# A change to a kernel

A Trainium2 kernel in Tile. Each change is traced through the code before it is run; then its result is given, and at the end why.

## The inputs

From the reference program:

~~~python
D_MODEL = 1024
BATCH = 1
SEQ = 2048
DEPTH = 1
MIX_WIDTH = 2 * D_MODEL
GDN_WIDTH = MIX_WIDTH // 2
MLSTM_WIDTH = MIX_WIDTH - GDN_WIDTH
GDN_HEADS = 8
GDN_DK = GDN_WIDTH // GDN_HEADS
GDN_DV = GDN_WIDTH // GDN_HEADS
MLSTM_HEADS = 8
MLSTM_DV = MLSTM_WIDTH // MLSTM_HEADS
MLSTM_DQK = MLSTM_DV // 2
CONV_K = 5
CHUNK = 64
RMS_EPS = 1e-6
L2_EPS = 1e-6
GDN_IN_SIZES = (GDN_WIDTH, GDN_WIDTH, GDN_WIDTH, GDN_WIDTH, 2 * GDN_HEADS, 2 * GDN_HEADS)
MLSTM_IN_SIZES = (MLSTM_HEADS * MLSTM_DQK, MLSTM_HEADS * MLSTM_DQK, MLSTM_WIDTH, MLSTM_WIDTH, MLSTM_WIDTH, 4 * MLSTM_HEADS)
GDN_IN = sum(GDN_IN_SIZES)
MLSTM_IN = sum(MLSTM_IN_SIZES)
IN_WIDTH = GDN_IN + MLSTM_IN
kernel_name = 'hybrid_gdn_mlstm_bidir_block'
_drawn_inputs = setup_inputs
def setup_inputs(seed: int = 0) -> dict:
    key = jax.random.key(seed)
    ks = jax.random.split(key, 16)
    f32 = jnp.float32
    x = jax.random.normal(ks[0], (BATCH, SEQ, D_MODEL), f32)
    norm_pre_w = 1.0 + 0.02 * jax.random.normal(ks[1], (DEPTH, D_MODEL), f32)
    w_in = jax.random.normal(ks[2], (DEPTH, D_MODEL, IN_WIDTH), f32) * (D_MODEL ** -0.5)
    gdn_conv_w = jax.random.normal(ks[3], (DEPTH, CONV_K, 3 * GDN_WIDTH), f32) * (CONV_K ** -0.5)
    gdn_a_log = jnp.log(jax.random.uniform(ks[4], (DEPTH, 2, GDN_HEADS), f32, 1.0, 16.0))
    dt = jnp.exp(jax.random.uniform(ks[5], (DEPTH, 2, GDN_HEADS), f32, float(np.log(1e-3)), float(np.log(1e-1))))
    gdn_dt_bias = dt + jnp.log(-jnp.expm1(-dt))
    gdn_norm_w = 1.0 + 0.02 * jax.random.normal(ks[6], (DEPTH, GDN_DV), f32)
    mlstm_conv_w = jax.random.normal(ks[7], (DEPTH, CONV_K, 2 * MLSTM_HEADS * MLSTM_DQK), f32) * (CONV_K ** -0.5)
    i_bias = 0.1 * jax.random.normal(ks[8], (DEPTH, 2, MLSTM_HEADS), f32)
    f_bias = jnp.linspace(3.0, 6.0, MLSTM_HEADS, dtype=f32) + 0.1 * jax.random.normal(ks[9], (DEPTH, 2, MLSTM_HEADS), f32)
    mlstm_gate_bias = jnp.concatenate([i_bias, f_bias], axis=1)
    mlstm_norm_w = 1.0 + 0.02 * jax.random.normal(ks[10], (DEPTH, MLSTM_WIDTH), f32)
    w_out = jax.random.normal(ks[11], (DEPTH, MIX_WIDTH, D_MODEL), f32) * (MIX_WIDTH ** -0.5)
    norm_post_w = 1.0 + 0.02 * jax.random.normal(ks[12], (DEPTH, D_MODEL), f32)
    return {'x': x, 'norm_pre_w': norm_pre_w, 'w_in': w_in, 'gdn_conv_w': gdn_conv_w,
            'gdn_a_log': gdn_a_log, 'gdn_dt_bias': gdn_dt_bias, 'gdn_norm_w': gdn_norm_w,
            'mlstm_conv_w': mlstm_conv_w, 'mlstm_gate_bias': mlstm_gate_bias, 'mlstm_norm_w': mlstm_norm_w,
            'w_out': w_out, 'norm_post_w': norm_post_w}
def setup_inputs(seed=0):
    import zlib
    import numpy as np
    out = dict(_drawn_inputs(seed))
    spreads = {}
    factors = {}
    for name, (base, spread) in spreads.items():
        noise = np.random.default_rng([zlib.crc32(name.encode()), seed]).standard_normal(out[name].shape)
        drawn = base * np.exp(spread * noise) if base else spread * noise
        out[name] = jnp.asarray(drawn.astype(out[name].dtype))
    for name, factor in factors.items():
        out[name] = (out[name] * factor).astype(out[name].dtype)
    return out
~~~

## The kernel

This version passes the check below. Parts that the changes do not touch are left out, as marked.

~~~python
from contextlib import ExitStack
import concourse.bass as bass
import concourse.tile as tile
from concourse import mybir
from concourse.masks import make_identity
from concourse._compat import with_exitstack
F32 = mybir.dt.float32
F32R = mybir.dt.float32r
AF = mybir.ActivationFunctionType
ALU = mybir.AluOpType
PSUM = bass.MemoryType.PSUM
DRAM = bass.MemoryType.DRAM
P = 128
TB = 512
# ... lines 15 to 37 left out
):
    nc = tc.nc
    S, D = x.shape[1], x.shape[2]
    H = D // P
    KC = D // P
    NC = S // P
    NB = S // TB
    CB = TB // P
    U = 2 * H
    GW = H * P
    M0 = 4 * GW + 4 * H
    QW = H * 64
    x2, out2, win, wout = x[0], out[0], w_in[0], w_out[0]
    const = ctx.enter_context(tc.tile_pool(name="const", bufs=1, reuse_waits="tile"))
# ... lines 52 to 65 stand in the diff
    acc_d = dram.tile([P, NC, D], F32, name="acc_d")
    ident = const.tile([P, P], F32, name="ident")
    make_identity(nc, ident)
    half = const.tile([P, CB], F32, name="half")
    nc.gpsimd.memset(half, 0.5)
    mhalf = const.tile([P, CB], F32, name="mhalf")
    nc.gpsimd.memset(mhalf, -0.5)
    npre = const.tile([P, KC], F32, name="npre")
# ... lines 74 to 79 left out
    def cvec(name, src, n):
        t = const.tile([P, n], F32, name=name)
        nc.sync.dma_start(out=t, in_=src.partition_broadcast(P))
# ... lines 83 to 99 left out
    def run(gen):
        for _ in gen:
            pass
    def lead(fill):
        for _ in range(6 * KC):
# ... lines 105 to 108 left out
    def weave(side, fill, n_side, n_fill, extra=iter(()), every=1):
        i = at = 0
        for share in side:
            i += 1
            share = share or 1
            at += share
            for _ in range(n_fill * at // n_side - n_fill * (at - share) // n_side):
                next(fill, None)
            if i % every == 0:
                next(extra, None)
        run(extra)
    def finish_block(pool, ps, tag, o, so, b, zslot, eps_col, gain):
# ... lines 121 to 132 left out
        nc.gpsimd.tensor_tensor(
            out=o, in0=o, in1=rs.unsqueeze(2).broadcast_to([P, CB, P]), op=ALU.mult
        )
        def rest():
            pt = ps.tile([P, TB], F32, tag=tag, name="pt")
# ... lines 138 to 150 left out
    with ExitStack() as p1:
        hpool = p1.enter_context(tc.tile_pool(name="hpool", bufs=1, reuse_waits="tile"))
        wpool = p1.enter_context(tc.tile_pool(name="wpool", bufs=4, reuse_waits="tile"))
        ps_a = p1.enter_context(tc.tile_pool(name="ps_a", bufs=3, space=PSUM, reuse_waits="tile"))
        ps_t = p1.enter_context(tc.tile_pool(name="ps_t", bufs=2, space=PSUM, reuse_waits="tile"))
        hh, hl = [], []
        for b in range(NB):
            hh.append(hpool.tile([P, KC, TB], F32R, name=f"hh{b}"))
            hl.append(hpool.tile([P, KC, TB], F32R, name=f"hl{b}"))
# ... lines 160 to 191 stand in the diff
            order += [[(i * GW + h * P, P)] for i in (1, 0, 2)]
        order += [[(3 * GW + h * P, P)] for h in range(NZ, H)]
        for i in range(H // 2):
            order += [[(M0 + QW + i * P, P)], [(M0 + 2 * QW + 2 * i * P, P)]]
            order += [[(M0 + i * P, P)], [(M0 + 2 * QW + (2 * i + 1) * P, P)]]
# ... lines 197 to 206 stand in the diff
        later = []
        def flush():
            now = later[:]
            later.clear()
# ... lines 211 to 216 stand in the diff
                for i, (l, r) in enumerate(((wh, hh), (wh, hl), (wl, hh))):
                    nc.tensor.matmul(
                        ps, l[:, k % KH, :], r[b][:, k, :],
                        start=(k == 0 and i == 0), stop=(k == KC - 1 and i == 2),
                    )
                    yield
            flush()
            return ps
        gdn = p1.enter_context(ExitStack())
        c1 = gdn.enter_context(tc.tile_pool(name="c1", bufs=1, reuse_waits="tile"))
        nG = c1.tile([P, U, NC], F32, name="nG")
        sc = c1.tile([P, U, NC], F32, name="sc")
# ... lines 229 to 232 left out
        def gdn_z(h, pool, bufs):
            w = take_w(3 * GW + h * P)
            for b in range(NB):
                ps = yield from project(w, b)
                zt = pool.tile([P, TB], F32, tag="tk", name="zt", bufs=bufs)
                nc.scalar.activation(out=zt, in_=ps, func=AF.Silu)
                nc.sync.dma_start(out=zg_d[h][:, b * TB : (b + 1) * TB], in_=zt)
        def gates(go, gs, psg):
# ... lines 241 to 257 left out
            ga = gs.enter_context(tc.tile_pool(name="ga", bufs=1, reuse_waits="tile"))
# ... lines 259 to 273 left out
            Y = ga.tile([P, 3 * U, NC], F32, name="Y")
# ... lines 275 to 365 left out
            for q in range(NB):
                for d, rhs in ((0, ident), (1, anti)):
# ... lines 368 to 386 left out
                    wait.append((mr, q, d))
                    if len(wait) > 1:
                        columns(*wait.pop(0))
            yield KC
            columns(*wait.pop(0))
# ... lines 392 to 422 left out
        with ExitStack() as st_:
            zpool = st_.enter_context(tc.tile_pool(name="zpool", bufs=1, reuse_waits="tile"))
            rstack = st_.enter_context(ExitStack())
            rp = rstack.enter_context(tc.tile_pool(name="rp", bufs=1, side="right", reuse_waits="tile"))
            grow = rp.tile([2 * NG, S], F32, name="grow")
            fill = chain([gdn_z(h, zpool, 3) for h in range(NZ)])
            with ExitStack() as xs_:
                xp = xs_.enter_context(tc.tile_pool(name="xp", bufs=2, reuse_waits="tile"))
                ps_x = xs_.enter_context(tc.tile_pool(name="ps_x", bufs=3, space=PSUM, reuse_waits="tile"))
                for src, n, dst in ((gdn_conv_w, n_gct, gcw), (mlstm_conv_w, n_mct, mcw)):
                    raw = xp.tile([5 * n, P], F32, tag="cwr", name="cwr")
                    nc.sync.dma_start(out=raw, in_=src[0].rearrange("k (t p) -> (k t) p", p=P))
                    pt = ps_t.tile([P, TB], F32, tag="tr", name="pt")
                    nc.tensor.transpose(pt[:, : 5 * n], raw, ident[: 5 * n, : 5 * n])
                    nc.vector.tensor_copy(out=dst, in_=pt[:, : 5 * n])
                for b in range(NB):
                    xs = []
                    for i in range(CB):
# ... lines 441 to 448 left out
                        )
                        rs = xp.tile([P, 1], F32, tag=f"rs{i}", name="rs")
                        nc.gpsimd.tensor_tensor(out=rs, in0=ss, in1=mhalf[:, 0:1], op=ALU.pow)
                        nc.vector.tensor_scalar(
                            out=xt, in0=xt, scalar1=rs, scalar2=None, op0=ALU.mult
# ... lines 454 to 459 stand in the diff
                        for i in range(CB):
                            nc.tensor.transpose(
                                pt[:, i * P : (i + 1) * P], xs[i][:, k * P : (k + 1) * P], ident
                            )
                        nc.scalar.activation(
                            out=hh[b][:, k, :], in_=pt, func=AF.Copy, scale=npre[:, k : k + 1]
                        )
                        nc.vector.scalar_tensor_tensor(
                            out=hl[b][:, k, :], in0=pt, scalar=npre[:, k : k + 1],
                            in1=hh[b][:, k, :].bitcast(F32), op0=ALU.mult, op1=ALU.subtract,
                        )
                    ps = ps_a.tile([P, TB], F32, tag="acc", name="acc")
                    for k, part in [(0, 0), (0, 1)] + [(k, i) for k in range(1, KC) for i in (1, 0)]:
                        n, h_ = (2 * NG, hh) if part == 0 else (NG, hl)
                        nc.tensor.matmul(
                            ps[:n], wg[k // KH][0][:, k % KH, :n], h_[b][:, k, :],
                            start=(k + part == 0), stop=(k == KC - 1 and part == 0),
                        )
                    nc.scalar.copy(out=grow[:, b * TB : (b + 1) * TB], in_=ps[: 2 * NG, :])
                    for _ in range(3 * KC + (b == NB - 1)):
                        next(fill, None)
# ... lines 481 to 488 left out
        def conv_tile(pool, c0, cw, n_ct, ct, place, consume):
# ... lines 490 to 504 left out
            for b in range(NB):
                ps = yield from project(w, b)
                raw = pool.tile([P, TB + 4], F32, tag="raw", name="raw", bufs=3)
# ... lines 508 to 528 left out
        def bcol(t, u, cs, w=P):
            return t[:, u, cs].unsqueeze(2).broadcast_to([P, cs.stop - cs.start, w])
        PB = CB
        gps = gdn.enter_context(ExitStack())
        ps_k = gps.enter_context(tc.tile_pool(name="ps_k", bufs=3, space=PSUM, reuse_waits="tile"))
        with tc.tile_pool(name="cpool", bufs=2, reuse_waits="tile") as cpool:
            def new_acc(b):
                return cpool.tile([P, TB], F32, tag="acc", name="cacc")
            def gdn_k(h):
                def consume(so, b):
                    cs = slice(b * CB, (b + 1) * CB)
# ... lines 540 to 554 left out
                    tk = cpool.tile([P, CB, P], F32, tag="tk", name="tk", bufs=3)
# ... lines 556 to 558 left out
            def gdn_q(h):
                kqs = {}
                dg = cpool.tile([P, 32, 2 * NC], F32, tag="dg", name="dg", bufs=1)
                def place(b):
                    kq = cpool.tile([P, 2, TB], F32, tag="kq", name="kq")
# ... lines 564 to 569 left out
                def consume(so, b):
                    kq = kqs.pop(b)
                    cs = slice(b * CB, (b + 1) * CB)
                    nc.sync.dma_start(
                        out=kv_d[h][:, cs, 3, :], in_=so.rearrange("p (c i) -> p c i", i=P)
                    )
                    pt = transposed(so)
                    e = ssq[:, h, cs]
                    sumsq(cpool, pt, e)
# ... lines 579 to 582 left out
                    for d in range(2):
                        u = d * H + h
                        e = cpool.tile([P, CB, P], F32, tag=f"E{d}", name="E")
# ... lines 586 to 589 left out
                        nc.gpsimd.tensor_tensor(out=e, in0=e, in1=bcol(nG, u, cs), op=ALU.add)
                        nc.gpsimd.affine_select(
                            out=e, in_=e, compare_op=ALU.is_ge, fill=NEG, base=0,
                            pattern=[[0, CB], [1 if d == 0 else -1, P]],
                            channel_multiplier=-1 if d == 0 else 1,
                        )
# ... lines 596 to 602 stand in the diff
                        c = b * CB + i
                        ts_ = slice(i * P, (i + 1) * P)
                        pk = ps_k.tile([P, 2, P], F32, tag="kk", name="pk")
                        nc.tensor.matmul(pk, kq[:, 1, ts_], kq[:, :, ts_], start=True, stop=True)
# ... lines 607 to 624 stand in the diff
                yield from conv_tile(cpool, h * P, gcw, n_gct, h, place, consume)
            def gdn_v(h):
                def consume(so, b):
                    cs = slice(b * CB, (b + 1) * CB)
                    pt = transposed(so)
                    tk = cpool.tile([P, CB, P], F32, tag="tk", name="tk", bufs=3)
                    nc.vector.tensor_tensor(out=tk, in0=pt, in1=bcol(nk, h, cs), op=ALU.mult)
                    nc.sync.dma_start(out=kv_d[h][:, cs, 2, :], in_=tk)
                yield from conv_tile(cpool, 2 * GW + h * P, gcw, n_gct, 2 * H + h, new_acc, consume)
            def gdn_head(h):
                yield from gdn_k(h)
                yield from gdn_q(h)
                yield from gdn_v(h)
            for h in range(H):
                run(gdn_head(h))
            flush()
        gdn.close()
        def macc(b):
            return mpool.tile([P, TB], F32, tag="acc", name="cacc")
        def m_k(i):
            def consume(so, b):
                cs = slice(b * CB, (b + 1) * CB)
                pt = transposed(so)
                nc.sync.dma_start(
                    out=mkq_d[i].rearrange("j p c s i -> (j p) c s i")[:, cs, 0, :],
                    in_=so.rearrange("p (c i) -> p c i", i=P),
# ... lines 651 to 657 stand in the diff
                            in1=bcol(wkc, d * H + h, cs, 64), op=ALU.mult,
                        )
                    nc.sync.dma_start(
                        out=mwv_d[h][:, cs, 0:P], in_=tk.rearrange("p c d k -> p c (d k)")
                    )
            yield from conv_tile(mpool, M0 + QW + i * P, mcw, n_mct, H // 2 + i, macc, consume)
# ... lines 664 to 683 stand in the diff
                pt = transposed(vt)
                tk = mpool.tile([P, CB, P + 1], F32, tag="raw", name="tv", bufs=3)
                nc.gpsimd.memset(tk[:, :, P : P + 1], 1.0)
                nc.vector.tensor_copy(out=tk[:, :, 0:P], in_=pt)
                nc.sync.dma_start(
                    out=mwv_d[h][:, b * CB : (b + 1) * CB, P : 2 * P + 1], in_=tk
                )
            w = take_w(M0 + 2 * QW + h * P)
            for b in range(NB):
                ps = yield from project(w, b)
                vt = mpool.tile([P, TB], F32, tag="acc", name="vt")
                nc.scalar.copy(out=vt, in_=ps)
                later.append(lambda vt=vt, b=b: consume(vt, b))
        def m_oz(h):
            sg = []
            w = take_w(M0 + 2 * QW + GW + h * P)
            for b in range(NB):
                ps = yield from project(w, b)
                sg.append(mpool.tile([P, TB], F32, tag="sg", name="sg", bufs=NB))
                nc.scalar.activation(out=sg[b], in_=ps, func=AF.Sigmoid)
            w = take_w(M0 + 2 * QW + 2 * GW + h * P)
            for b in range(NB):
                ps = yield from project(w, b)
                zt = mpool.tile([P, TB], F32, tag="zt", name="zt")
                nc.scalar.activation(out=zt, in_=ps, func=AF.Silu)
# ... lines 709 to 713 left out
        def diag_inverse(h):
            a = inv.tile([P, 32, 32], F32, tag="A", name="dg", bufs=1)
            nc.sync.dma_start(out=a, in_=dg_d[h])
            m = inv.tile([P, 32, 32], F32, tag="M", name="dw", bufs=1)
            nc.vector.transpose(out=flat(m), in_=flat(a))
            L = inv.tile([P, 32, 32], F32, tag="A", name="dl", bufs=1)
            nc.vector.tensor_tensor(out=L, in0=m, in1=m.rearrange("p a b -> p b a"), op=ALU.add)
            M = inv.tile([P, 32, 32], F32, tag="M", name="dm", bufs=1)
            Mf = flat(M)
            nc.vector.memset(Mf, 0.0)
            nc.vector.memset(Mf[:, ::33], 1.0)
            tmp = inv.tile([P, 16 * 16], F32, tag="tmp", name="tmp", bufs=1)
            yield
            for j in range(31):
                n, m_ = 31 - j, j + 1
                tv = tmp[:, : n * m_].rearrange("p (n m) -> p n m", m=m_)
                nc.vector.tensor_tensor(
                    out=tv, in0=L[:, j, j + 1 : 32].unsqueeze(2).broadcast_to([P, n, m_]),
                    in1=M[:, j : j + 1, 0:m_].broadcast_to([P, n, m_]), op=ALU.mult,
                )
                nc.vector.tensor_tensor(
                    out=M[:, j + 1 : 32, 0:m_], in0=M[:, j + 1 : 32, 0:m_], in1=tv,
                    op=ALU.subtract,
                )
                if j % 3 == 2:
                    yield
            S = inv.tile([P, 32, 32], F32, tag="A", name="ds", bufs=1)
            nc.scalar.activation(out=flat(S), in_=Mf, func=AF.Copy, scale=mfb[:, 0:1])
            nc.vector.scalar_tensor_tensor(
                out=S, in0=M.rearrange("p a b -> p b a"), scalar=mfb[:, 1:2], in1=S,
                op0=ALU.mult, op1=ALU.add,
            )
            inverted.append(S)
        def place_inverse():
            S = inverted.pop()
            nc.vector.transpose(out=flat(ZD), in_=flat(S))
# ... lines 750 to 831 stand in the diff
                        nc.tensor.matmul(ps[d][:, 0], kv[d][:, 0, :], st[d], start=True, stop=True)
                    for d, (u, c) in enumerate(us):
                        r[d] = sp.tile([P, P], F32, tag=f"r{d}", name="r", bufs=1)
                        nc.vector.scalar_tensor_tensor(
                            out=r[d], in0=ps[d][:, 0], scalar=neG[:, u, c : c + 1],
                            in1=kv[d][:, 2, :], op0=ALU.mult, op1=ALU.add,
                        )
                    yield SHARES[0]
                for d in range(2):
                    nc.tensor.matmul(ps[d][:, 1], uq[d][:, 1, :], r[d], start=True, stop=True)
                w = []
                for d, (u, c) in enumerate(us):
                    w.append(sp.tile([P, 2, P], F32, tag=f"w{d}", name="w", bufs=1))
                    tc_ = tail[:, u, c : c + 1]
                    if t < NC - 1 and d == 0:
                        nc.vector.tensor_scalar(
                            out=w[d][:, 1], in0=ps[d][:, 1], scalar1=tc_, scalar2=None, op0=ALU.mult
                        )
                    elif t < NC - 1:
                        nc.scalar.activation(
                            out=w[d][:, 1], in_=ps[d][:, 1], func=AF.Copy, scale=tc_
                        )
                for d in range(2):
                    if d == 0:
                        nc.scalar.copy(out=w[d][:, 0], in_=ps[d][:, 1])
# ... lines 857 to 864 left out
                for d, (u, c) in enumerate(us):
                    if t < NC - 1:
                        sn.append(sp.tile([P, P], F32, tag=f"S{d}", name="sn"))
# ... lines 868 to 878 left out
                st = sn
                while ready and ready[0][0] <= h * NC + t:
                    ready.pop(0)[1]()
                for d, c in enumerate(cs):
                    b = c // CB
                    if b not in ob:
                        ob[b] = sp.tile([P, CB, P], F32, tag="ob", name="ob", bufs=max(NB + 1, 4))
                        so[b] = sp.tile([P, CB], F32, tag="so", name="so", bufs=max(NB + 1, 4))
# ... lines 887 to 895 left out
                    else:
# ... lines 897 to 899 left out
                        nc.vector.tensor_tensor(out=oc, in0=oc, in1=po[:, d, 1], op=ALU.subtract)
                        junk = sp.tile([P, P], F32, tag="junk", name="junk", bufs=1)
                        nc.scalar.activation(
                            out=junk, in_=oc, func=AF.Square, accum_out=so[b][:, c % CB : c % CB + 1]
                        )
                    if left[b] == 0:
                        rest = finish_block(
                            sp, ps_t, "tr", ob[b], so[b], b, h,
                            ssq[:, h, b * CB : (b + 1) * CB], gnw,
                        )
                        ready.append((h * NC + t + 2, rest))
                yield SHARES[2]
            done.extend(ready)
        MC = 4
        with ExitStack() as st_:
            inv = st_.enter_context(tc.tile_pool(name="inv", bufs=1, reuse_waits="tile"))
            ps_m = st_.enter_context(tc.tile_pool(name="ps_m", bufs=3, space=PSUM, reuse_waits="tile"))
            mpool = st_.enter_context(tc.tile_pool(name="mpool", bufs=2, reuse_waits="tile"))
            AX = inv.tile([P, NC, 64], F32, name="AX")
            nc.gpsimd.memset(AX, 0.0)
            AXn = inv.tile([P, 2 * NC, 32], F32, name="AXn")
            ZD = inv.tile([P, 32, 2 * NC], F32, name="ZD")
            mfb = inv.tile([P, 2], F32, name="mfb")
            nc.vector.tensor_reduce(
                out=mfb, in_=ident.rearrange("p (b d c) -> p d b c", d=2, c=NC),
# ... lines 925 to 951 stand in the diff
            lp = st_.enter_context(tc.tile_pool(name="lp", bufs=4, side="right", reuse_waits="tile"))
            sp = st_.enter_context(tc.tile_pool(name="sp", bufs=2, reuse_waits="tile"))
            ps_s = st_.enter_context(tc.tile_pool(name="ps_s", bufs=2, space=PSUM, reuse_waits="tile"))
            ps_o = st_.enter_context(tc.tile_pool(name="ps_o", bufs=1, space=PSUM, reuse_waits="tile"))
            mpool = st_.enter_context(tc.tile_pool(name="npool", bufs=2, reuse_waits="tile"))
            fill = chain([m_oz(h) for h in range(H)])
            with tc.manual_schedule(engines={mybir.EngineType.PE}):
                lead(fill)
                weave(
                    chain([scan(h) for h in range(H)]), fill,
                    H * (sum(SHARES) * NC - SHARES[0]), (2 * H * NB * 3 - 6 - TAIL) * KC,
                )
                run(fill)
                flush()
                for _, f in done:
                    f()
                done.clear()
    with ExitStack() as p2:
        VW = P + 1
        DW = min(512, D)
        ND = D // DW
        NA = min(N_AHEAD, NC)
        wo = p2.enter_context(tc.tile_pool(name="wo", bufs=1, side="right", reuse_waits="tile"))
        cp = p2.enter_context(tc.tile_pool(name="cp", bufs=2, side="right", reuse_waits="tile"))
        def load_wo(pool, e, engines):
            a = pool.tile([P, D], F32R, name=f"woh{e}")
            b_ = pool.tile([P, D], F32R, name=f"wol{e}")
            for n in range(ND):
                ns = slice(n * DW, (n + 1) * DW)
                raw = cp.tile([P, DW], F32, tag="wr", name="wr", bufs=4)
# ... lines 982 to 987 left out
        def load_cat(pool, c, g):
            ch = pool.tile([P, H, P], F32R, tag=f"ch{g}", name="ch")
            cl = pool.tile([P, H, P], F32R, tag=f"cl{g}", name="cl")
            raw = cp.tile([P, H, P], F32, tag="ct", name="ct", bufs=1)
# ... lines 992 to 996 left out
        def product(po, parts, n, g, first, last):
            ch, cl = parts
            ns = slice(n * DW, (n + 1) * DW)
            for i in range(H):
                wh, wl = wos[g * H + i]
                for j, (l, r) in enumerate(((ch, wh), (ch, wl), (cl, wh))):
                    nc.tensor.matmul(
                        po, l[:, i, :], r[:, ns],
                        start=(first and i == 0 and j == 0), stop=(last and i == H - 1 and j == 2),
                    )
                    yield
        def ahead(ps):
# ... lines 1009 to 1011 left out
            for c in range(NA):
                nxt = load_cat(cp, c + 1, 0) if c + 1 < NA else None
                for n in range(ND):
                    po = ps.tile([P, DW], F32, tag="po", name="po")
                    yield from product(po, parts, n, 0, True, True)
                    a = cp.tile([P, DW], F32, tag="acc", name="acc")
                    nc.scalar.copy(out=a, in_=po)
                    nc.sync.dma_start(out=acc_d[:, c, n * DW : (n + 1) * DW], in_=a)
                parts = nxt
        with ExitStack() as st_:
            ms = st_.enter_context(tc.tile_pool(name="ms", bufs=2, reuse_waits="tile"))
            ps_m = st_.enter_context(tc.tile_pool(name="ps_m", bufs=1, space=PSUM, reuse_waits="tile"))
            ps_c = st_.enter_context(tc.tile_pool(name="ps_c", bufs=1, space=PSUM, reuse_waits="tile"))
            ps_q = st_.enter_context(tc.tile_pool(name="ps_q", bufs=2, space=PSUM, reuse_waits="tile"))
            ps_n = st_.enter_context(tc.tile_pool(name="ps_n", bufs=2, space=PSUM, reuse_waits="tile"))
            ps_o = st_.enter_context(tc.tile_pool(name="ps_o", bufs=2, space=PSUM, reuse_waits="tile"))
            Cs = [ms.tile([P, NC, 2, VW], F32, name=f"C{i}", bufs=1) for i in range(2)]
            for C in Cs:
                nc.vector.memset(C[0:64, 0, 0, :], 0.0)
# ... lines 1031 to 1036 stand in the diff
                def load(b):
                    wvs[h, b] = ms.tile([P, CB, P + VW], F32, tag="wv", name="wv", bufs=6)
                    nc.sync.dma_start(out=wvs[h, b], in_=mwv_d[h][:, b * CB : (b + 1) * CB, :])
                if h == 0:
                    for b in range(NB):
                        load(b)
                for t in range(NC):
# ... lines 1044 to 1059 left out
                            op0=ALU.mult, op1=ALU.add,
                        )
                    if t > 0:
                        nc.scalar.copy(out=C[64:128, t - 1, 1, :], in_=pc[64:128])
                    yield
            def weights(h, c):
# ... lines 1066 to 1076 stand in the diff
                        t = ms.tile([P, CB, P], F32, tag=f"rb{d}", name="rb")
                        nc.sync.dma_start(
                            out=t.rearrange("p c i -> p (c i)"),
                            in_=rv_d[d * H + h, bs].partition_broadcast(P),
                        )
                        nc.gpsimd.affine_select(
                            out=t, in_=t, compare_op=ALU.is_ge, fill=NEG, base=0,
# ... lines 1084 to 1086 left out
                        rb.append(t)
                    blk[h, b] = (kq, qe, rb)
                kq, qe, rb = blk[h, b]
                i = c % CB
                pq = ps_q.tile([P, P], F32, tag="pq", name="pq")
                nc.tensor.matmul(pq, kq[:, i, 0, :], kq[:, i, 1, :], start=True, stop=True)
                E = ms.tile([P, 2, P], F32, tag="E", name="E")
# ... lines 1094 to 1098 left out
                W = ms.tile([P, 2, P], F32, tag="W", name="W")
                nc.vector.scalar_tensor_tensor(
                    out=W, in0=E, scalar=0.125, in1=pq.unsqueeze(1).broadcast_to([P, 2, P]),
# ... lines 1102 to 1104 left out
            def core():
                items = [(h, NC - 1 - i) for h in range(H) for i in range(NC)]
                ready = []
# ... lines 1108 to 1110 left out
                for k, (h, c) in enumerate(items):
# ... lines 1112 to 1126 left out
                    if c % CB == CB - 1:
                        o = ms.tile([P, CB, P], F32, tag="o", name="o", bufs=3)
                        so = ms.tile([P, CB], F32, tag="so", name="so", bufs=3)
                    i = c % CB
                    qe, v = blk[h, b][1], wvs[h, b][:, i, P:]
# ... lines 1132 to 1158 left out
            fill = ahead(ps_o)
# ... lines 1160 to 1174 left out
        def finish_chunk(c, pos):
            cs = slice(c * P, (c + 1) * P)
# ... lines 1177 to 1190 left out
            for n in range(ND):
                ns = slice(n * DW, (n + 1) * DW)
# ... lines 1193 to 1232 left out
def kernel(**inputs):
# ... lines 1234 to 1240 left out
    for name in _INS:
        a = _np.ascontiguousarray(inputs[name])
        arrays[f"in_{name}_dram"] = a
        args.append(nc.dram_tensor(f"in_{name}_dram", a.shape, _mybir.dt.from_np(a.dtype), kind="ExternalInput").ap())
    dt = _mybir.dt.from_np(_np.dtype("float32"))
    args.append(nc.dram_tensor("out_0_dram", inputs["x"].shape, dt, kind="ExternalOutput").ap())
# ... lines 1247 to 1250 left out
~~~

## The check

Each version is built for the chip and then run in the instruction-level simulator with its race detector on. The run must end, and the outputs must be finite and agree with the reference within bounds. A version can fail by a data race, a semaphore race, a deadlock, NaN or inf, wrong values, a read of memory that it has not written, or a refusal by the build. The simulator fills memory that was never written with NaN and refuses most reads of bytes that still belong to an earlier tile. Tile gives a tile its slot at its first write; tiles of one tag take their slots in the order in which the code first writes them, while other ready work may be reordered; a deadlock over slots is found when the kernel is built. The race detector takes semaphore waits and drains, with what follows from them, as order. Queue order serves between TensorE's matmuls and transposes, except in the row-tile case below; on another engine it does not order a compute instruction's write after an earlier compute instruction's read, whatever the distance. It also counts as data races, when nothing orders them, two engines on one PSUM bank and 32-partition quadrant, reads included; two matmuls from different row tiles of one tiling mode into one bank and quadrant; and two Pool instructions in which different Q7 cores both read or both write the same 16 partitions, the cores being counted from each operand's start partition. A wait on an engine's compute instruction covers its earlier compute instructions. Most reads of SBUF or PSUM bytes last written under another tensor's name are refused, padding included.

## Change 1, to the kernel above

~~~diff
--- before.py
+++ after.py
@@ -52,14 +52,13 @@
     cstack = ctx.enter_context(ExitStack())
     cols = cstack.enter_context(tc.tile_pool(name="cols", bufs=1, reuse_waits="tile"))
     dram = ctx.enter_context(tc.tile_pool(name="dram", bufs=1, space=DRAM))
-    uq_d = [dram.tile([P, 2, NC, 2, P], F32, name=f"uq_d{h}") for h in range(H)]
+    uq_d = [dram.tile([P, 2, 2, NC, P], F32, name=f"uq_d{h}") for h in range(H)]
     kv_d = [dram.tile([P, NC, 4, P], F32, name=f"kv_d{h}") for h in range(H)]
     dg_d = [dram.tile([P, 32, 2 * NC], F32, name=f"dg_d{h}") for h in range(H)]
     zg_d = [dram.tile([P, S], F32, name=f"zg_d{h}") for h in range(2 * H)]
     cat_d = dram.tile([P, NC, 2 * H, P], F32, name="cat_d")
     grow_d = dram.tile([U, S], F32, name="grow_d")
     mkq_d = [dram.tile([2, 64, NC, 2, P], F32, name=f"mkq_d{i}") for i in range(H // 2)]
-    mqe_d = [dram.tile([2, 2, 64, S], F32, name=f"mqe_d{i}") for i in range(H // 2)]
     mwv_d = [dram.tile([P, NC, 2 * P + 1], F32, name=f"mwv_d{h}") for h in range(H)]
     rv_d = dram.tile([U, S], F32, name="rv_d")
     in_d = dram.tile([U, S], F32, name="in_d")
@@ -160,32 +159,6 @@
         NZ = H // 2
         KH = max(1, KC // 2)
         KR = max(1, KC // 4)
-        def load_w(segs):
-            halves = []
-            for k0 in range(0, KC, KH):
-                wh = wpool.tile([P, KH, P], F32R, tag="wh", name="wh")
-                n = sum(w for _, w in segs)
-                wl = wpool.tile([P, KH, P], F32R, tag="wl", name="wl") if n == P else None
-                for j0 in range(0, KH, KR):
-                    raw = wpool.tile([P, KR, P], F32, tag="wr", name="wr", bufs=2)
-                    o = 0
-                    for c0, w in segs:
-                        nc.sync.dma_start(
-                            out=raw[:, :, o : o + w],
-                            in_=win[(k0 + j0) * P : (k0 + j0 + KR) * P, c0 : c0 + w].rearrange(
-                                "(k p) c -> p k c", p=P
-                            ),
-                        )
-                        o += w
-                    js = slice(j0, j0 + KR)
-                    hi = wh[:, js, :n]
-                    lo = wl[:, js] if n == P else wh[:, js, n : 2 * n]
-                    nc.scalar.copy(out=hi, in_=raw[:, :, :n])
-                    nc.gpsimd.tensor_tensor(
-                        out=lo, in0=raw[:, :, :n], in1=hi.bitcast(F32), op=ALU.subtract
-                    )
-                halves.append((wh, wl))
-            return halves
         order = [[(4 * GW, 4 * H), (M0 + 2 * QW + 3 * GW, 4 * H)]]
         order += [[(3 * GW + h * P, P)] for h in range(NZ)]
         for h in range(H):
@@ -197,10 +170,46 @@
         for h in range(H):
             order += [[(M0 + 2 * QW + i * GW + h * P, P)] for i in (1, 2)]
         ready = []
+        def weights_in():
+            for segs in order:
+                halves = []
+                n = sum(w for _, w in segs)
+                for k0 in range(0, KC, KR):
+                    raw = wpool.tile([P, KR, P], F32, tag="wr", name="wr", bufs=2)
+                    o = 0
+                    for c0, w in segs:
+                        nc.sync.dma_start(
+                            out=raw[:, :, o : o + w],
+                            in_=win[k0 * P : (k0 + KR) * P, c0 : c0 + w].rearrange(
+                                "(k p) c -> p k c", p=P
+                            ),
+                        )
+                        o += w
+                    yield
+                    j0 = k0 % KH
+                    if j0 == 0:
+                        wh = wpool.tile([P, KH, P], F32R, tag="wh", name="wh")
+                        wl = (
+                            wpool.tile([P, KH, P], F32R, tag="wl", name="wl") if n == P else None
+                        )
+                        halves.append((wh, wl))
+                    js = slice(j0, j0 + KR)
+                    hi = wh[:, js, :n]
+                    lo = wl[:, js] if n == P else wh[:, js, n : 2 * n]
+                    nc.scalar.copy(out=hi, in_=raw[:, :, :n])
+                    nc.gpsimd.tensor_tensor(
+                        out=lo, in0=raw[:, :, :n], in1=hi.bitcast(F32), op=ALU.subtract
+                    )
+                    if k0 + KR == KC:
+                        ready.append((segs[0][0], halves))
+                    yield
+        incoming = weights_in()
+        def trickle():
+            next(incoming, None)
+            next(incoming, None)
         def take_w(c0):
-            while len(ready) < 2 and order:
-                segs = order.pop(0)
-                ready.append((segs[0][0], load_w(segs)))
+            while not ready:
+                trickle()
             at, w = ready.pop(0)
             assert at == c0
             return w
@@ -211,6 +220,7 @@
             for f in now:
                 f()
         def project(w, b):
+            trickle()
             ps = ps_a.tile([P, TB], F32, tag="acc", name="acc")
             for k in range(KC):
                 wh, wl = w[k // KH]
@@ -454,6 +464,9 @@
                         )
                         xs.append(xt)
                     if b == 0:
+                        next(incoming)
+                        while len(ready) < 2:
+                            trickle()
                         wg = take_w(4 * GW)
                     for k in range(KC):
                         pt = (ps_t, ps_x)[k % 2].tile([P, TB], F32, tag="tr", name="pt")
@@ -596,7 +609,7 @@
                         nc.scalar.activation(out=e, in_=e, func=AF.Exp)
                         E.append(e)
                     T2 = [
-                        cpool.tile([P, PB, 2, P], F32, tag="T2", name="T2", bufs=3)
+                        cpool.tile([P, 2, PB, P], F32, tag="T2", name="T2", bufs=3)
                         for _ in range(2)
                     ]
                     for i in range(PB):
@@ -607,18 +620,18 @@
                         for d in range(2):
                             u = d * H + h
                             nc.vector.scalar_tensor_tensor(
-                                out=T2[d][:, i], in0=pk, scalar=sc[:, u, c : c + 1],
+                                out=T2[d][:, :, i], in0=pk, scalar=sc[:, u, c : c + 1],
                                 in1=E[d][:, i].unsqueeze(1).broadcast_to([P, 2, P]),
                                 op0=ALU.mult, op1=ALU.mult,
                             )
                     for d in range(2):
-                        nc.sync.dma_start(out=uq_d[h][:, d, cs], in_=T2[d])
+                        nc.sync.dma_start(out=uq_d[h][:, d, :, cs], in_=T2[d])
                         at = d * NC + b * CB
                         for q in range(4):
                             qs = slice(q * 32, (q + 1) * 32)
                             nc.gpsimd.tensor_copy(
                                 out=dg[qs, :, at : at + CB],
-                                in_=T2[d][qs, :, 1, qs].rearrange("p c i -> p i c"),
+                                in_=T2[d][qs, 1, :, qs].rearrange("p c i -> p i c"),
                             )
                     if b == NB - 1:
                         nc.sync.dma_start(out=dg_d[h], in_=dg)
@@ -651,7 +664,7 @@
                 )
                 for j in range(2):
                     h, hs = 2 * i + j, slice(j * 64, (j + 1) * 64)
-                    tk = mpool.tile([P, CB, 2, 64], F32, tag="tk", name="tk", bufs=3)
+                    tk = mpool.tile([P, CB, 2, 64], F32, tag="tk", name="tk")
                     for d in range(2):
                         nc.vector.tensor_tensor(
                             out=tk[:, :, d, :], in0=pt[:, :, hs],
@@ -664,20 +677,10 @@
         def m_q(i):
             def consume(so, b):
                 cs = slice(b * CB, (b + 1) * CB)
-                bs = slice(b * TB, (b + 1) * TB)
                 nc.sync.dma_start(
                     out=mkq_d[i].rearrange("j p c s i -> (j p) c s i")[:, cs, 1, :],
                     in_=so.rearrange("p (c i) -> p c i", i=P),
                 )
-                for d in range(2):
-                    ib = mpool.tile([P, TB], F32, tag="ib", name="ib", bufs=3)
-                    u = d * H + 2 * i
-                    nc.sync.dma_start(
-                        out=ib,
-                        in_=in_d[u : u + 2, bs].unsqueeze(1).broadcast_to([2, 64, TB]),
-                    )
-                    nc.gpsimd.tensor_tensor(out=ib, in0=ib, in1=so, op=ALU.mult)
-                    nc.sync.dma_start(out=mqe_d[i][:, d, :, bs], in_=ib)
             yield from conv_tile(mpool, M0 + i * P, mcw, n_mct, i, macc, consume)
         def m_v(h):
             def consume(vt, b):
@@ -750,82 +753,126 @@
             nc.vector.transpose(
                 out=AXn.rearrange("p u x -> p x u"), in_=S.rearrange("p a b -> p b a")
             )
+        def place_ax():
             for b in range(4):
                 bs, at = slice(b * 32, (b + 1) * 32), b % 2 * 32
                 u = b // 2 * NC
                 nc.scalar.copy(out=AX[bs, :, at : at + 32], in_=AXn[bs, u : u + NC, :])
-        def merge(h):
-            def mm(o_, l, r):
-                nc.tensor.matmul(o_, l, r, start=True, stop=True)
-            for q in range(0, NC, MC):
-                qs = slice(q, q + MC)
-                Z = inv.tile([P, 2, MC, P], F32, tag="Z", name="Z", bufs=2)
-                nc.sync.dma_start(out=Z, in_=uq_d[h][:, :, qs, 1, :])
+        def mm(o_, l, r):
+            nc.tensor.matmul(o_, l, r, start=True, stop=True)
+        class Merge:
+            def __init__(self, s):
+                self.h, q = s // (NC // MC), s % (NC // MC) * MC
+                self.q, self.qs = q, slice(q, q + MC)
+                self.Z = inv.tile([P, 2, MC, P], F32, tag="Z", name="Z", bufs=4)
+                nc.sync.dma_start(out=self.Z, in_=uq_d[self.h][:, :, 1, self.qs, :])
+            def diagonal(self):
+                q = self.q
                 for b in range(4):
                     bs = slice(b * 32, (b + 1) * 32)
-                    for d in range(2):
-                        nc.gpsimd.tensor_copy(
-                            out=Z[bs, d, :, bs],
-                            in_=ZD[bs, :, d * NC + q : d * NC + q + MC].rearrange("p x c -> p c x"),
-                        )
-                F, B = Z[:, 0], Z[:, 1]
-                A, X, Y = AX[:, qs], AXn[:, qs], AXn[:, NC + q : NC + q + MC]
+                    nc.gpsimd.tensor_copy(
+                        out=self.Z[bs, :, :, bs],
+                        in_=ZD[bs].rearrange("p x (d c) -> p d c x", d=2)[:, :, self.qs],
+                    )
+            def first(self):
+                F, B, q = self.Z[:, 0], self.Z[:, 1], self.q
+                X, Y = AXn[:, self.qs], AXn[:, NC + q : NC + q + MC]
                 pv = ps_m.tile([P, MC, 32], F32, tag="mg", name="pv")
                 for c in range(MC):
                     mm(pv[32:64, c], F[0:32, c, 32:64], X[0:32, c])
                     mm(pv[0:32, c], B[32:64, c, 0:32], Y[32:64, c])
                     mm(pv[96:128, c], F[64:96, c, 96:128], X[64:96, c])
                     mm(pv[64:96, c], B[96:128, c, 64:96], Y[96:128, c])
-                yield
-                VV = inv.tile([P, MC, 32], F32, tag="VV", name="VV", bufs=1)
-                nc.scalar.mul(out=VV, in_=pv, mul=-1.0)
-                p1_ = ps_m.tile([P, 2, MC, 32], F32, tag="mg", name="p1_")
+                self.VV = inv.tile([P, MC, 32], F32, tag="VV", name="VV", bufs=1)
+                nc.scalar.mul(out=self.VV, in_=pv, mul=-1.0)
+            def second(self):
+                F, B, A, VV = self.Z[:, 0], self.Z[:, 1], AX[:, self.qs], self.VV
+                px = ps_m.tile([P, 2, MC, 32], F32, tag="mg", name="p12")
                 for c in range(MC):
-                    mm(p1_[0:32, 0, c], VV[32:64, c], F[32:64, c, 32:64])
-                    mm(p1_[32:64, 0, c], VV[0:32, c], B[0:32, c, 0:32])
-                    mm(p1_[64:96, 0, c], VV[96:128, c], F[96:128, c, 96:128])
-                    mm(p1_[96:128, 0, c], VV[64:96, c], B[64:96, c, 64:96])
-                p2_ = ps_m.tile([P, MC, 32], F32, tag="mg", name="p2_")
+                    mm(px[0:32, 0, c], VV[32:64, c], F[32:64, c, 32:64])
+                    mm(px[32:64, 0, c], VV[0:32, c], B[0:32, c, 0:32])
+                    mm(px[64:96, 0, c], VV[96:128, c], F[96:128, c, 96:128])
+                    mm(px[96:128, 0, c], VV[64:96, c], B[64:96, c, 64:96])
                 for c in range(MC):
-                    mm(p2_[32:64, c], F[32:64, c, 32:64], VV[32:64, c])
-                    mm(p2_[64:96, c], B[64:96, c, 64:96], VV[64:96, c])
-                nc.vector.tensor_copy(out=A[32:64, :, 0:32], in_=p2_[32:64])
-                nc.vector.tensor_copy(out=A[64:96, :, 32:64], in_=p2_[64:96])
-                nc.scalar.copy(out=F[0:32, :, 32:64], in_=p1_[0:32, 0])
-                nc.scalar.copy(out=B[32:64, :, 0:32], in_=p1_[32:64, 0])
-                nc.scalar.copy(out=F[64:96, :, 96:128], in_=p1_[64:96, 0])
-                nc.scalar.copy(out=B[96:128, :, 64:96], in_=p1_[96:128, 0])
-                yield
+                    mm(px[32:64, 1, c], F[32:64, c, 32:64], VV[32:64, c])
+                    mm(px[64:96, 1, c], B[64:96, c, 64:96], VV[64:96, c])
+                nc.vector.tensor_copy(out=A[32:64, :, 0:32], in_=px[32:64, 1])
+                nc.vector.tensor_copy(out=A[64:96, :, 32:64], in_=px[64:96, 1])
+                nc.scalar.copy(out=F[0:32, :, 32:64], in_=px[0:32, 0])
+                nc.scalar.copy(out=B[32:64, :, 0:32], in_=px[32:64, 0])
+                nc.scalar.copy(out=F[64:96, :, 96:128], in_=px[64:96, 0])
+                nc.scalar.copy(out=B[96:128, :, 64:96], in_=px[96:128, 0])
+            def third(self):
+                F, B, A = self.Z[:, 0], self.Z[:, 1], AX[:, self.qs]
                 pv = ps_m.tile([P, MC, 64], F32, tag="mg", name="pv2")
                 for c in range(MC):
                     mm(pv[64:128, c], F[0:64, c, 64:128], A[0:64, c])
                     mm(pv[0:64, c], B[64:128, c, 0:64], A[64:128, c])
-                yield
-                V2 = inv.tile([P, MC, 64], F32, tag="V2", name="V2", bufs=1)
-                nc.scalar.mul(out=V2, in_=pv, mul=-1.0)
+                self.V2 = inv.tile([P, MC, 64], F32, tag="V2", name="V2", bufs=1)
+                nc.scalar.mul(out=self.V2, in_=pv, mul=-1.0)
+            def fourth(self):
+                F, B, V2 = self.Z[:, 0], self.Z[:, 1], self.V2
                 px = ps_m.tile([P, MC, 64], F32, tag="mg", name="px")
                 for c in range(MC):
                     mm(px[0:64, c], V2[64:128, c], F[64:128, c, 64:128])
                     mm(px[64:128, c], V2[0:64, c], B[0:64, c, 0:64])
                 nc.scalar.copy(out=F[0:64, :, 64:128], in_=px[0:64])
                 nc.scalar.copy(out=B[64:128, :, 0:64], in_=px[64:128])
-                nc.sync.dma_start(out=uq_d[h][:, :, qs, 1, :], in_=Z)
+                nc.sync.dma_start(out=uq_d[self.h][:, :, 1, self.qs, :], in_=self.Z)
+        def merges():
+            per = NC // MC
+            N = H * per
+            ms = {}
+            def at(s, part):
+                if 0 <= s < N:
+                    getattr(ms[s], part)()
+            ms[0] = Merge(0)
+            run(diag_inverse(0))
+            place_inverse()
+            at(0, "diagonal")
+            place_ax()
+            yield
+            side = iter(())
+            for s in range(N + 1):
+                if s % per == 0 and s // per + 1 < H:
+                    side = diag_inverse(s // per + 1)
+                at(s - 1, "third")
+                if s % per == 0 and 0 < s < N:
+                    place_ax()
+                at(s, "first")
+                if s + 1 < N:
+                    ms[s + 1] = Merge(s + 1)
+                if (s + 1) % per == 0 and s + 1 < N:
+                    run(side)
+                    place_inverse()
+                next(side, None)
+                next(side, None)
+                yield
+                at(s - 1, "fourth")
+                ms.pop(s - 1, None)
+                at(s, "second")
+                at(s + 1, "diagonal")
+                next(side, None)
+                next(side, None)
                 yield
         done = []
         LEAD = 240
         def scan(h):
             ob, so, left, ready = {}, {}, {}, done[:]
             done.clear()
-            st = [None, None]
+            st, pair = [None, None], [None, None]
             for t in range(NC):
-                cs, kv, uq, ps = (t, NC - 1 - t), [], [], []
+                cs, kv, ps = (t, NC - 1 - t), [], []
                 us = [(d * H + h, c) for d, c in enumerate(cs)]
                 for d, c in enumerate(cs):
                     kv.append(lp.tile([P, 4, P], F32, tag="kv", name="kv"))
                     nc.sync.dma_start(out=kv[d], in_=kv_d[h][:, c])
-                    uq.append(lp.tile([P, 2, P], F32, tag="uq", name="uq"))
-                    nc.sync.dma_start(out=uq[d], in_=uq_d[h][:, d, c])
+                    if t % 2 == 0:
+                        c0 = c - c % 2
+                        pair[d] = lp.tile([P, 2, 2, P], F32, tag="uq", name="uq")
+                        nc.sync.dma_start(out=pair[d], in_=uq_d[h][:, d, :, c0 : c0 + 2])
                     ps.append(ps_s.tile([P, 3, P], F32, tag="st", name="ps"))
+                uq = [pair[d][:, :, c % 2] for d, c in enumerate(cs)]
                 r = [kv[d][:, 2, :] for d in range(2)]
                 if t > 0:
                     for d in range(2):
@@ -925,27 +972,21 @@
                 axis=mybir.AxisListType.XY, op=ALU.add,
             )
             fill = chain(
-                [gdn_z(h, mpool, 3) for h in range(NZ, H)]
+                [gdn_z(h, mpool, 2) for h in range(NZ, H)]
                 + [
                     g_ for i in range(H // 2)
                     for g_ in (m_k(i), m_v(2 * i), m_q(i), m_v(2 * i + 1))
                 ]
             )
-            ns = 4 * NC // MC
+            ns = 2 * (H * NC // MC + 1)
             n = ((H - NZ + 2 * H) * NB * 3) * KC - LEAD
             with tc.manual_schedule(engines={mybir.EngineType.PE}):
                 inverted = []
-                run(diag_inverse(0))
-                place_inverse()
+                side = merges()
+                next(side)
                 for _ in range(LEAD):
                     next(fill, None)
-                for h in range(H):
-                    weave(
-                        merge(h), fill, ns, n * (h + 1) // H - n * h // H,
-                        diag_inverse(h + 1) if h + 1 < H else iter(()),
-                    )
-                    if inverted:
-                        place_inverse()
+                weave(side, fill, ns, n)
                 run(fill)
                 flush()
         with ExitStack() as st_:
@@ -1031,6 +1072,9 @@
                 nc.vector.memset(C[64:128, NC - 1, 1, :], 0.0)
                 nc.gpsimd.memset(C[0:64, :, 1, :], 0.0)
                 nc.gpsimd.memset(C[64:128, :, 0, :], 0.0)
+            kqs = [ms.tile([P, CB, 2, P], F32, name=f"kq{i}", bufs=1) for i in range(2)]
+            for kq in kqs:
+                nc.gpsimd.memset(kq[64:128, :, 0, :], 0.0)
             wvs, blk = {}, {}
             def states(h):
                 C = Cs[h % 2]
@@ -1066,11 +1110,18 @@
                 b = c // CB
                 if c % CB == CB - 1:
                     bs = slice(b * TB, (b + 1) * TB)
-                    kq = ms.tile([64, CB, 2, P], F32, tag="kq", name="kq")
-                    nc.sync.dma_start(out=kq, in_=mkq_d[h // 2][h % 2][:, b * CB : (b + 1) * CB])
+                    kq = kqs[(h * NB + b) % 2]
+                    src = mkq_d[h // 2][h % 2][:, b * CB : (b + 1) * CB]
+                    nc.sync.dma_start(out=kq[0:64], in_=src)
+                    nc.sync.dma_start(out=kq[64:128, :, 1, :], in_=src[:, :, 1, :])
                     qe = ms.tile([P, TB], F32, tag="qe", name="qe")
                     nc.sync.dma_start(
-                        out=qe, in_=mqe_d[h // 2][h % 2].rearrange("d p n -> (d p) n")[:, bs]
+                        out=qe,
+                        in_=in_d[h : h + H + 1 : H, bs].unsqueeze(1).broadcast_to([2, 64, TB]),
+                    )
+                    nc.gpsimd.tensor_tensor(
+                        out=qe.rearrange("p (c i) -> p c i", i=P),
+                        in0=qe.rearrange("p (c i) -> p c i", i=P), in1=kq[:, :, 1, :], op=ALU.mult,
                     )
                     rb = []
                     for d in range(2):
~~~

### Trace

1. Hunks in order, with H=8, KC=8, NC=16, NB=4, KH=4, KR=2, MC=4.
- `uq_d` becomes `[P, d, s, c, i]`; `mqe_d` is dropped.
- `load_w` is removed.
- Generator `weights_in`, `trickle`, new `take_w`: tags `wr` (2), `wh`, `wl` (4).
- `project` calls `trickle()`.
- At `b == 0`, `incoming` is primed until two weights are ready.
- `T2` becomes `[P, 2, PB, P]`.
- Its writer, its store and the `dg` copy follow that layout.
- `tk` in `mpool` goes from 3 to 2 buffers.
- `m_q` loses `ib` and the `mqe_d` store.
- `merge` becomes class `Merge` and `merges`: `Z` has 4 buffers, PSUM tiles `p1_` and `p2_` become one `px` of tag `mg`, `place_ax` is split off; `scan` loads `uq` in pairs.
- `gdn_z` gets 2 buffers; one `weave` with `ns`.
- Two fixed `kqs` tiles with a memset.
- `weights` loads `kq` on 128 partitions and forms `qe` on Pool.

2. Weight stream. A weight has 4 chunks and two yields per chunk. `next(incoming)` issues the DMA of W0 chunk 0; each `trickle` then converts one chunk and issues the next DMA. Eight trickles give `ready = [W0, W1]`. In `gdn_z`, four `project` calls on W1 convert the four chunks of W2, so W2 is ready at the next `take_w`. The body of `conv_tile` is partly left out; its printed loop also makes four `project` calls.
Can `wh` deadlock? W(n+1) half 0 takes the slot of W(n-1) half 0, whose matmuls all precede it in the code. The exception is W2, which needs the slot of W0, read by the gate matmuls up to `b = 3`. Those need `hh`, `hl`, W0 and an `acc` slot, and the `acc` tiles between them need only W1. This region lies outside `manual_schedule`, so the W2 conversion can be held back without a cycle. For W0, `n = 64`, and only `raw[:, :, :n]` is read, which the two DMAs fill.

3. Layout. `T2[d][:, :, i]` is `[P, 2, P]`, the shape of `pk`. The store `uq_d[h][:, d, :, cs]` is `[P, 2, 4, P]`, the shape of `T2[d]`. `T2[d][qs, 1, :, qs]` picks the same s=1 blocks as `[qs, :, 1, qs]`. `Merge` loads and stores `[:, :, 1, qs, :]`, shape `[P, 2, MC, P]`. All four agree.

4. Order in `merges`, per=4, N=32. `Merge(0)`, `diag_inverse(0)`, `place_inverse`, `diagonal(0)` and `place_ax` come first.
- s=0: `first(0)`, `Merge(1)`, then `second(0)`, `diagonal(1)`.
- s=3: `first(3)` reads `AXn` before `place_inverse` rewrites it. `diagonal(3)` read `ZD` at s=2, and `diagonal(4)` follows the rewrite.
- s=4: `third(3)` reads `AX[:, 12:16]`, then `place_ax` loads head 1, then `second(4)` writes `A`.
- s=32: only `third(31)` and `fourth(31)` run.

`diag_inverse` yields 1 + 10 times; the twelfth `next` at s=2 appends `S`, so `inverted.pop()` at s=3 finds it. The loop yields 2 × 33 = 66 times and `ns = 2 * (32 + 1) = 66`. At most three `Z` tiles are live against 4 slots. `VV` is read in `second(s)` before `first(s+1)` writes the next one, and `V2` is read in `fourth(s-1)` before `third(s)`. The Pool copy in `diagonal` has `[32, 2, 4, 32]` on both sides, both starting at partition `b * 32`.

5. PSUM in `first`, `third`, `fourth`. In `first`, quadrant 1 is written only from rows 0:32, quadrant 0 from rows 32:64, quadrant 3 from 64:96, quadrant 2 from 96:128: one row tile per quadrant. In `third` and `fourth`, partitions 64:128 come from rows 0:64 and partitions 0:64 from rows 64:128. Each quadrant again has a single writer tile.

6. PSUM in `second`. `px = ps_m.tile([P, 2, MC, 32], ...)` is 256 fp32, 1 KiB per partition, so both halves lie in one 2 KiB bank. The row tile follows from the operands' start partition and the column tile from the output's. All matmuls here are 32 × 32 tiles.
- `mm(px[32:64, 0, c], VV[0:32, c], B[0:32, c, 0:32])`: row tile 0, quadrant 1.
- `mm(px[32:64, 1, c], F[32:64, c, 32:64], VV[32:64, c])`: row tile 32, quadrant 1.
- `mm(px[64:96, 0, c], VV[96:128, c], ...)`: row tile 96, quadrant 2.
- `mm(px[64:96, 1, c], B[64:96, c, 64:96], VV[64:96, c])`: row tile 64, quadrant 2.

Does anything order the second loop after the first? Tile gives these two TensorE loops queue order only, and the check does not accept that across row tiles of one tiling mode in one bank and quadrant. The second loop reads `F`, `B` and `VV`, which the first loop has already waited for, so it brings no wait on a producer that itself followed the first loop. The copies out of `px` come after both loops, so they bring no wait between the two. The Trainium skill, "PSUM — Partial Sum Buffer", states that different row tiles may not access one bank at once, that software must synchronise them, and that on the chip this raised the collision error. The removed `p1_` and `p2_` were both live and so sat in separate banks; that separation is gone. Two unordered writes from different row tiles now meet in one bank and quadrant, first in `second(0)`.

7. The VectorE reads `px[32:64, 1]` and the ScalarE reads `px[32:64, 0]` also share bank and quadrant now. They belong to one tensor on two engines, a pair that Tile's bank tracker serialises. Every `mm` has `start=True, stop=True`, so clearing written-bits destroys no sum.

8. `scan` pairs. t=0: d=0 has c=0, c0=0; d=1 has c=15, c0=14, index 1. t=1: c=1 index 1, c=14 index 0. t=14: c0=14 and c0=0; t=15 uses c=15 and c=0. `uq[d][:, 1, :]` is still s=1. Two pairs are live against 4 slots.

9. Space. In the merge phase `Z` grows by 2 × 4096 B, while `ib` frees 6144 B and `tk` 2048 B: net zero. `gdn_z(h, mpool, 2)` matches the 2 buffers of tag `tk`. `uq` adds 4096 B in the scan phase; that total cannot be formed, since allocations are left out. `kqs` takes 2 × 4096 B per partition, as tag `kq` did.

10. Phase 2. `kq[64:128, :, 0, :]` is zero by memset, `kq[0:64]` and `kq[64:128, :, 1, :]` come by DMA, so every byte is written before the K=128 matmul, and the upper half adds zero times finite q. Blocks run b=3,2,1,0 and `(h * 4 + b) % 2` alternates, also across heads. `in_d[h : h + 9 : 8]` gives rows h and h+8, for h=7 rows 7 and 15, which reproduces the old `(d p)` layout of `qe`. The Pool multiply has SBUF operands starting at partition 0 and reads s=1, bytes that the memset does not touch. The `in_d` to `qe` dependency stays a DRAM tile edge, written in lines left out.

11. Weighing. Steps 2 to 5 and 7 to 10 show no certain build refusal, deadlock or wrong index; the scan-phase space total is the one open build risk. Step 6 holds on every schedule, because no wait exists between the two loops. The forecast is a data race on the `px` bank, quadrants 1 and 2, at the first `Merge.second`.

Verdict before the run: it fails with a data race (chance of passing: 6 in 100).

### Result

The version failed with a data race.

~~~text
PsumBankConflict: PSUM bank conflict (core 0): PE WRITE(p12_8910) and the earlier PE WRITE(p12_8910) both use PSUM bank 7, partitions 32-63, and nothing orders them: the earlier instruction is PE instruction #3818 and engine PE is only synchronized with PE instructions through #3779. PSUM collision: two Tensor Engine matmuls from different row tiles (stationary operands at SBUF partitions 0 and 32, tiling mode 32x32) write the same PSUM bank quadrant (partitions 32-63 and 32-63) without ordering. The PE array runs different row tiles of one tiling mode concurrently; on trn2 this is NRT error 1004 (PSUM_COLLISION) at 4 or more fp32 columns per matmul and silently wrong sums at 1-2 columns.
Prior Instruction I-8924 :  PE Matmult out=[dt.float32@p12_8910_set+8288:[[256, 32], [1, 32]]] in=[dt.float32@Z_8416_set+896:[[1024, 32], [1, 32]], dt.float32@VV_8847_set+96:[[128, 32], [1, 32]]] start_tensor_calc=True stop_tensor_calc=True tile_size=(32, 32) tile_position=(0, 32) 
Current Instruction I-8927 :  PE Matmult out=[dt.float32@p12_8910_set+8320:[[256, 32], [1, 32]]] in=[dt.float32@VV_8847_set+4096:[[128, 32], [1, 32]], dt.float32@Z_8416_set+32800:[[1024, 32], [1, 32]]] start_tensor_calc=True stop_tensor_calc=True tile_size=(32, 32) tile_position=(32, 32) 
~~~

## Trying a fix

Step 6 already found it: I-8924 is `mm(px[32:64, 0, c], VV[0:32, c], ...)`, row tile 0; I-8927 is `mm(px[32:64, 1, c], F[32:64, c, 32:64], ...)`, row tile 32; both write `p12_8910`, bank 7. The halves need separate banks; queue order cannot serve.

~~~diff
--- before.py
+++ after.py
@@ -788,5 +788,5 @@
             def second(self):
                 F, B, A, VV = self.Z[:, 0], self.Z[:, 1], AX[:, self.qs], self.VV
-                px = ps_m.tile([P, 2, MC, 32], F32, tag="mg", name="p12")
+                px = ps_m.tile([P, 1, MC, 32], F32, tag="mg", name="p1_")
                 for c in range(MC):
                     mm(px[0:32, 0, c], VV[32:64, c], F[32:64, c, 32:64])
@@ -794,9 +794,10 @@
                     mm(px[64:96, 0, c], VV[96:128, c], F[96:128, c, 96:128])
                     mm(px[96:128, 0, c], VV[64:96, c], B[64:96, c, 64:96])
+                py = ps_m.tile([P, MC, 32], F32, tag="mg", name="p2_")
                 for c in range(MC):
-                    mm(px[32:64, 1, c], F[32:64, c, 32:64], VV[32:64, c])
-                    mm(px[64:96, 1, c], B[64:96, c, 64:96], VV[64:96, c])
-                nc.vector.tensor_copy(out=A[32:64, :, 0:32], in_=px[32:64, 1])
-                nc.vector.tensor_copy(out=A[64:96, :, 32:64], in_=px[64:96, 1])
+                    mm(py[32:64, c], F[32:64, c, 32:64], VV[32:64, c])
+                    mm(py[64:96, c], B[64:96, c, 64:96], VV[64:96, c])
+                nc.vector.tensor_copy(out=A[32:64, :, 0:32], in_=py[32:64])
+                nc.vector.tensor_copy(out=A[64:96, :, 32:64], in_=py[64:96])
                 nc.scalar.copy(out=F[0:32, :, 32:64], in_=px[0:32, 0])
                 nc.scalar.copy(out=B[32:64, :, 0:32], in_=px[32:64, 0])
~~~

`px` and `py` are live together, so they hold different banks, and each quadrant of either has one row tile. Per step tag `mg` now has five tiles on three slots: `pv2`, `pv`, fourth's `px`, `px`, `py`. Each reuses a slot whose reader depends only on earlier matmuls, so no cycle forms. PSUM stays at eight banks. The failing version built, so SBUF fits; the scan and phase 2 may still hide a later fault. Chance of passing: 80 in 100.

The patched version passed the check.

The run confirms that separate banks remove the reported conflict; the patched version was not run on a chip. The patch cures the fault and adds no wait between the two loops. It gives up only the change's joint tile, returning to two in `second`; the merge pipeline stays. The forecast's "Per step tag `mg` now has five tiles" is false at the ends: s=0 has three and s=32 two.

## Why change 1 failed

The rule comes from the Trainium skill, "PSUM — Partial Sum Buffer": different row tiles may not access one bank at once, and software must order them. Disjoint columns are no defence. The earlier kernel issued these matmuls unordered too, but its `p1_` and `p2_`, live together, kept them in separate banks. A chip can be harmed: the page measured error 1004 from 4 fp32 columns per matmul, and these write 32 (not run on a chip).

The trace in hindsight. Step 6 decided it. Its second pair, row tiles 96 and 64 on quadrant 2, is not in the message; the patched version separates it too. That the failure falls in `second(0)` is likely, not named. The patched version differs from the failing one only in `second`, and its pass settles for the build and the simulator the scan-phase space left open in step 9 and the `wh` slot question of step 2. Step 2 (`conv_tile`) and step 10 (the writer of `in_d`) rested on left-out lines and said so.

To carry over. When a change merges two PSUM tiles into one that fits a single bank, list for every matmul the start partition of its operands and the quadrant of its output. Two row tiles of one tiling mode on the same bank and quadrant need separate live tiles, a wait or an explicit drain; disjoint columns and queue order do not protect them.
